# A change to a kernel

A Trainium2 kernel in raw Bass. Each change is traced through the code before it is run; then its result is given, and at the end why.

## The inputs

From the reference program:

~~~python
D_MODEL = 2048
BATCH = 1
SEQ = 256
DEPTH = 1
CTX_LEN = 256
GRID_W = 64
MIX_WIDTH = D_MODEL
MLSTM_HEAD_DIM = 128
MLSTM_HEADS = (MIX_WIDTH // 2) // MLSTM_HEAD_DIM
MLSTM_WIDTH = MLSTM_HEADS * MLSTM_HEAD_DIM
MLSTM_CHUNK = 128
DIFF_V_DIM = 128
DIFF_QK_DIM = DIFF_V_DIM // 2
DIFF_HEADS = (MIX_WIDTH - MLSTM_WIDTH) // DIFF_V_DIM
DIFF_WIDTH = DIFF_HEADS * DIFF_V_DIM
ROPE_FREQS = DIFF_QK_DIM // 4
ROPE_BASE = 10000.0
Q_BLOCK = 128
D_FF = 5632
CONV_W = 3
N_MOD = 6
EPS = 1e-6
OFF_MQ = 0
OFF_MK = MLSTM_WIDTH
OFF_MV = 2 * MLSTM_WIDTH
OFF_MO = 3 * MLSTM_WIDTH
OFF_MG = 4 * MLSTM_WIDTH
OFF_DQ = OFF_MG + 4 * MLSTM_HEADS
OFF_DK = OFF_DQ + DIFF_HEADS * 2 * DIFF_QK_DIM
OFF_DV = OFF_DK + DIFF_HEADS * 2 * DIFF_QK_DIM
IN_COLS = OFF_DV + DIFF_WIDTH
DEPTH_2 = 2
ROPE_THETA = 10000.0
GQA_HEADS = 8
GQA_KV_HEADS = 2
GQA_GROUP = GQA_HEADS // GQA_KV_HEADS
GQA_HEAD_DIM = 128
GQA_WIDTH = GQA_HEADS * GQA_HEAD_DIM
MLA_HEADS = 8
MLA_NOPE_DIM = 128
MLA_ROPE_DIM = 64
def setup_inputs(seed=0):
    out = dict(first_inputs(seed))
    for name, value in second_inputs(seed + 1).items():
        if name != "x":
            out[name + "_2"] = value
    return out
def setup_inputs(seed=0):
    import zlib
    import numpy as np
    out = dict(_drawn_inputs(seed))
    spreads = {}
    factors = {'g_pre_mix': 4.003,
     'g_post_mix': 3.4,
     'conv_qk_b': 8.0,
     'g_mlstm': 6.493,
     'lambda_q1': 8.0,
     'lambda_k1': 2.952,
     'lambda_q2': 2.944,
     'g_diff': 4.935,
     'g_pre_ffn': 2.818,
     'g_post_ffn': 3.78,
     'conv_ffn_b': 7.447,
     'ctx_2': 4.299,
     'b_ada_2': 8.0,
     'norm_g_2': 8.0,
     'q_gain_2': 8.0,
     'k_gain_2': 8.0,
     'cq_gain_2': 8.0,
     'ckv_gain_2': 8.0,
     'w_uq_2': 3.735,
     'final_g_2': 2.911}
    for name, (base, spread) in spreads.items():
        noise = np.random.default_rng([zlib.crc32(name.encode()), seed]).standard_normal(out[name].shape)
        drawn = base * np.exp(spread * noise) if base else spread * noise
        out[name] = __import__('jax').numpy.asarray(drawn.astype(out[name].dtype))
    for name, factor in factors.items():
        out[name] = (out[name] * factor).astype(out[name].dtype)
    return out
~~~

## The kernel

This version passes the check below. Parts that the changes do not touch are left out, as marked.

~~~python
import math
from contextlib import ExitStack
import numpy as np
import concourse.bass as bass
from concourse import mybir
F32 = mybir.dt.float32
F32R = mybir.dt.float32r
I32 = mybir.dt.int32
ACT = mybir.ActivationFunctionType
ALU = mybir.AluOpType
AX_X = mybir.AxisListType.X
P = 128
D = 2048
KT = D // P
LAT_TILES = (0, 1)
ALL_TILES = (0, 1, 2, 3)
CTX_TILES = (2, 3)
TOK = 4 * P
HEADS = 8
HD = 128
# ... lines 21 to 36 left out
C_IDENT, C_TRIU, C_TRIL = 0, 128, 256
# ... lines 38 to 44 left out
def host_constants():
# ... lines 46 to 49 left out
    lat, ctx = np.float32([1, 1, 0, 0, 1]), np.float32([0, 0, 1, 1, 1])
# ... lines 51 to 76 left out
    def __init__(self, kind, w, ktiles, col, width, tiles, lhs, act, dve, pe=None, pool=None, store=None):
        self.kind, self.w, self.ktiles, self.col, self.width = kind, w, ktiles, col, width
        self.tiles, self.lhs = tiles, lhs
# ... lines 80 to 135 left out
def build(nc, A):
    ctx = ExitStack()
    with ctx:
        def sem(name):
            return ctx.enter_context(nc.semaphore(name))
        BASE = 16512
        KB = 1024
# ... lines 143 to 147 left out
        def place(name, shape, at, dt=F32):
            return nc.alloc_sbuf_tensor_at(name, shape, dt, offset=at)
        bank = ctx.enter_context(nc.psum_tensor("bank", [P, 8 * 512], F32))
        banks = [bank[:, 512 * i:512 * i + 512] for i in range(8)]
# ... lines 152 to 168 left out
        ident = cst[:, C_IDENT:C_IDENT + P]
# ... lines 170 to 221 left out
        lat_lo = sem("lat_lo")
# ... lines 223 to 239 left out
        norm_split = sem("norm_split")
        t_pe = sem("t_pe")
        t_act = sem("t_act")
        t_dve = sem("t_dve")
        t_pool = sem("t_pool")
        a_prep = sem("a_prep")
# ... lines 246 to 251 stand in the diff
        a_exp = sem("a_exp")
        a_probs = sem("a_probs")
        a_tr = sem("a_tr")
        a_trcopy = sem("a_trcopy")
        a_pv = sem("a_pv")
        a_out = sem("a_out")
# ... lines 258 to 268 left out
        g_stored = [sem(f"g_stored{i}") for i in range(2)]
# ... lines 270 to 275 left out
        x_spill = nc.dram_tensor("x_spill", [2 * P, D], F32, kind="Internal").ap()
# ... lines 277 to 281 left out
        def stage(early=None, ready=None, fill=0, **engines):
            stage_count[0] += 1
            program.append(("stage", (early, ready, fill), engines))
# ... lines 285 to 375 left out
        def head_norms(dve, parts, stats, scratch, after=None):
# ... lines 377 to 503 left out
        stage(early={"act": s0_act_loads}, pool=s0_pool, pe=s0_pe, act=s0_act, dve=s0_dve)
# ... lines 505 to 521 left out
                    def act(e, g, i=i):
                        if i >= 2:
                            e.wait_ge(mod_out, i - 1)
                        e.activation(mrow[i % 2][0:4, :], banks[g.bank][0:4, :], ACT.Copy).then_inc(row_ready, 1)
# ... lines 526 to 534 left out
                    def dve(e, g, i=i, vec=vec, q=q):
                        e.wait_ge(mod_out, i + 1)
                        e.tensor_copy(modv[:, vec, 4 * q:4 * q + 4, :],
                                      banks[g.bank + 1][:, 8 * (i % 2):8 * (i % 2) + 8].rearrange("p (k c) -> p k c", c=2)
                                      ).then_inc(mod_evac_dve, 1)
# ... lines 540 to 545 left out
        def sum_groups(w, b, pair, blk, vec=None, both=0, row=None, gain=None):
            out = []
            for half in range(D // FMA_W):
# ... lines 549 to 555 left out
                turned = max(acc_used[a] for a in mine)
# ... lines 557 to 644 left out
        fill = {}
        n_seen = {"k": KT, "sq": 1, "res": 0}
# ... lines 647 to 651 left out
        def norm_join(group0, X, nt, z, tmp, hi, lo, gain, v_shift, v_scale, pre, late):
            kb = n_seen["k"]
# ... lines 654 to 659 left out
                def dve(e):
                    if q >= 2:
                        e.wait_ge(norm_tr, kb + 2 * q - 2)
                    for t in range(nt):
                        last = e.tensor_scalar(z[:, q % 2, t, :], X[:, t, 2 * P * q:2 * P * q + 2 * P], tiny[:, 56 + t:57 + t], None, ALU.mult)
                    last.then_inc(norm_rows, 1)
# ... lines 666 to 735 left out
            def pe(e, bank):
                e.wait_ge(lat_lo, n - 1)
                for t in range(len(tiles)):
                    mm = e.transpose(bank[:, P * t:P * t + P], X[:, t, P * k:P * k + P], ident)
                mm.then_inc(lat_tr, 1)
            def act(e, bank):
                e.wait_ge(lat_tr, n)
                e.activation(hi[:, k, 0:w], bank[:, 0:w], ACT.Copy, scale=vecT[:, scale + k:scale + k + 1]).then_inc(lat_hi, 1)
            def dve(e, bank):
                e.wait_ge(lat_hi, n)
                e.scalar_tensor_tensor(lo[:, k, 0:w], bank[:, 0:w], vecT[:, scale + k:scale + k + 1],
                                       hi[:, k, 0:w].bitcast(F32), ALU.mult, ALU.subtract).then_inc(lat_lo, 1)
# ... lines 748 to 750 left out
            def pe(e, bank):
                e.wait_ge(lat_lo, n - 1)
                for t in range(4):
                    mm = e.transpose(bank[:, P * t:P * t + P], X[:, t, :], ident)
                mm.then_inc(lat_tr, 1)
            def act(e, bank):
                e.wait_ge(lat_tr, n)
                e.activation(hi[:, :], bank[:, :], ACT.Copy).then_inc(lat_hi, 1)
            def dve(e, bank):
                e.wait_ge(lat_hi, n)
                e.tensor_tensor(lo[:, :], bank[:, :], hi[:, :].bitcast(F32), ALU.subtract).then_inc(lat_lo, 1)
            return pe, act, dve
        def turn_join(group0, X, tiles, hi, lo, order, held=0, more=None):
# ... lines 764 to 781 left out
                def act(e):
                    for i in (2 * q, 2 * q + 1):
                        e.wait_ge(cat_tr, base + i + 1)
                        e.activation(hi[:, 2 * order[q] + i % 2, 0:w], banks[b0 + i % 4][:, 0:w], ACT.Copy).then_inc(cat_hi_done, 1)
                return act
            def lo_dve(q):
                def dve(e):
                    for i in (2 * q, 2 * q + 1):
                        k = 2 * order[q] + i % 2
                        e.wait_ge(cat_hi_done, base + i + 1)
                        e.tensor_tensor(lo[:, k, 0:w], banks[b0 + i % 4][:, 0:w], hi[:, k, 0:w].bitcast(F32),
                                        ALU.subtract).then_inc(cat_lo_done, 1)
# ... lines 794 to 806 left out
            def turned(e):
# ... lines 808 to 810 left out
            def act(e, g):
                for j, t in enumerate(g.tiles):
                    if j % 2 == 0:
                        last = e.activation(dst(t), banks[g.bank + j][:, 0:g.width], func)
                last.then_inc(evac_act, 1)
            return act
        def dve_copies(dst):
            def dve(e, g):
                for j, t in enumerate(g.tiles):
                    if j % 2 == 1:
                        last = e.tensor_copy(dst(t), banks[g.bank + j][:, 0:g.width])
                last.then_inc(evac_dve, 1)
# ... lines 823 to 826 left out
            def act(e, g):
                for j, t in enumerate(g.tiles):
                    last = e.activation(dst(t), banks[g.bank + j][:, 0:g.width], ACT.Copy)
                last.then_inc(evac_act, 1)
            def dve(e, g):
                e.sem_inc(evac_dve, 1)
            return Group("A", w, ktiles, col, width, tiles, lhs, act, dve)
        a_items, a_heads, a_kheads = [0], [0], [0]
        def attention(nheads, qtiles, key_tiles, comps, scale, q_of, k_of, v_of, out_of, bufs, group=1, pool=None, extra={}, ahead=0, probs_free=None):
            qT, kT, Pb, PT = bufs
            nq, nk = len(qtiles), len(key_tiles)
            items = [(h, n) for h in range(nheads) for n in range(nq)]
            N = len(items)
            ib, hb, kb = a_items[0], a_heads[0], a_kheads[0]
# ... lines 841 to 844 left out
            keys = nk * P
# ... lines 846 to 849 left out
            if C == 2:
                q_bank, k_bank, scores_banks, turned, products = banks[7], banks[1], ((2, 3), (4, 5)), (0, 0), (6, 6)
            else:
                q_bank, k_bank, scores_banks, turned, products = banks[0], banks[1], ((2,), (3,)), (4, 5), (6, 7)
            lag = 3 - C
            def pe_prep(e, h):
                g = hb + h
                if new_k(h):
                    if h > 0:
                        e.wait_ge(a_kcopy, kidx(h))
                    for n, t in enumerate(key_tiles):
                        e.transpose(k_bank[:, P * n:P * n + P], k_of(h, t), ident)
                if h > 0:
                    e.wait_ge(a_qcopy, g)
                for n, t in enumerate(qtiles):
                    mm = e.transpose(q_bank[:, P * n:P * n + P], q_of(h, t), ident)
                mm.then_inc(a_prep, 1)
            def sbank(i, c):
                return banks[scores_banks[i % 2][c]]
            def pe_scores(e, i):
                h, n = items[i]
                gi = ib + i
                e.wait_ge(a_kcopy, kidx(h) + 1)
                e.wait_ge(a_qcopy, hb + h + 1)
                if i >= 2:
                    e.wait_ge(a_exp, gi - 1)
# ... lines 876 to 880 left out
                mm.then_inc(a_scores, 1)
            def pe_turn(e, i):
                gi = ib + i
                e.wait_ge(a_exp if C == 1 else a_probs, gi + 1)
# ... lines 885 to 889 left out
            def pe_pv(e, i):
# ... lines 891 to 893 left out
                if i >= lag:
                    e.wait_ge(a_out, gi - lag + 1)
# ... lines 896 to 899 left out
            def pe(e):
                for s in range(-3, N + 1):
                    if s in extra:
                        e.wait_ge(a_kcopy, kidx(items[min(s + 2, N - 1)][0]) + 1)
# ... lines 904 to 912 left out
            def act_kcopy(e, h):
                e.wait_ge(a_prep, hb + h + 1)
                if h >= 2 * group:
                    e.wait_ge(a_scores, ib + (h - group) * nq)
                e.activation(kT[:, kidx(h) % 2, 0:keys], k_bank[:, 0:keys], ACT.Copy).then_inc(a_kcopy, 1)
            def act_exp(e, i):
                gi = ib + i
                e.wait_ge(a_max, gi + 1)
                if i == 0 and probs_free is not None:
                    e.wait_ge(*probs_free)
# ... lines 923 to 927 left out
                last.then_inc(a_exp, 1)
            def stat(i, c, what, n=1):
                o = 72 + (i % 4) * 4 * C + what * C + c
                return tiny[:, o:o + n]
            def act_trcopy(e, i):
# ... lines 933 to 936 left out
                e.activation(PT[:, i % 2, 0:keys], banks[turned[i % 2]][:, 0:keys], ACT.Copy).then_inc(a_trcopy, 1)
# ... lines 938 to 950 left out
            def dve_qcopy(e, h):
                e.wait_ge(a_prep, hb + h + 1)
                if h >= 2:
                    e.wait_ge(a_scores, ib + (h - 1) * nq)
                last = e.tensor_scalar(qT[:, h % 2, 0:nq * P], q_bank[:, 0:nq * P], scale, None, ALU.mult)
                last.then_inc(a_qcopy, 1)
            def dve_max(e, i):
                e.wait_ge(a_scores, ib + i + 1)
                if i >= 4:
                    e.wait_ge(a_out, ib + i - 3)
# ... lines 961 to 963 left out
            def dve_probs(e, i):
                e.wait_ge(a_exp, ib + i + 1)
                if C == 1:
                    e.reciprocal(stat(i, 0, 2), stat(i, 0, 1)).then_inc(a_probs, 1)
# ... lines 968 to 970 left out
                e.scalar_tensor_tensor(Pb[:, i % 2, 0, 0:keys], Pb[:, i % 2, 1, 0:keys], stat(i, 0, 3),
                                       Pb[:, i % 2, 0, 0:keys], ALU.mult, ALU.add).then_inc(a_probs, 1)
            def dve_out(e, i):
                h, n = items[i]
                e.wait_ge(a_pv, ib + i + 1)
                e.wait_ge(a_probs, ib + i + 1)
                o = out_of(h, qtiles[n])
                e.tensor_scalar(o, banks[products[i % 2]][:, 0:P], stat(i, 0, 2), None, ALU.mult).then_inc(a_out, 1)
            def dve(e):
                for s in range(-3, N + 1):
                    if 0 <= s + 3 < N and items[s + 3][1] == 0:
                        dve_qcopy(e, items[s + 3][0])
                    if s in extra:
                        extra[s][2](e, k_bank)
                    if 0 <= s + 2 < N:
                        dve_max(e, s + 2)
                    if 0 <= s + 1 < N:
                        dve_probs(e, s + 1)
                    if 0 <= s - 1 < N:
                        dve_out(e, s - 1)
                    for n in range(ahead):
                        if s == N - 2 * (ahead - n) + 1:
# ... lines 993 to 1044 stand in the diff
                    e.wait_ge(a_trcopy, ib + i - 1)
                for j in range(len(span_of(i)[0])):
                    mm = e.transpose(banks[turned[i % 2]][:, P * j:P * j + P], Pb[:, i % 2, P * j:P * j + P], ident)
                mm.then_inc(a_tr, 1)
            def pe_pv(e, i):
                tiles = span_of(i)[0]
                e.wait_ge(a_trcopy, ib + i + 1)
                if i >= 2:
                    e.wait_ge(a_out, ib + i - 1)
                for j, t in enumerate(tiles):
                    mm = e.matmul(banks[products[i % 2]][:, 0:P], PT[:, i % 2, P * j:P * j + P], v_of(items[i][0], t),
# ... lines 1056 to 1064 stand in the diff
                        pe_turn(e, s)
                    if 0 <= s - 1 < N:
                        pe_pv(e, s - 1)
            def stat(i, what):
                o = 72 + 4 * (i % 4) + what
                return tiny[:, o:o + 1]
# ... lines 1071 to 1076 stand in the diff
                             bias=stat(i, 0), accum_out=stat(i, 1)).then_inc(a_exp, 1)
            def act_trcopy(e, i):
                keys = span_of(i)[2]
                e.wait_ge(a_tr, ib + i + 1)
                if i >= 2:
# ... lines 1082 to 1094 stand in the diff
                    e.wait_ge(a_out, ib + i - 3)
                e.reduce_max(stat(i, 0), banks[score_banks[i % 2]][:, 0:span_of(i)[2]], AX_X, negate=True).then_inc(a_max, 1)
            def dve_sums(e, i):
                e.wait_ge(a_exp, ib + i + 1)
# ... lines 1099 to 1121 stand in the diff
        mods = mod_groups(w_mod, b_mod, 0, [(0, 0), (1, 1)])
        w_ada, b_ada = A["w_ada_2"], A["b_ada_2"]
        sums_mix = sum_groups(w_mod, b_mod, 0, 2, row=0, gain=A["g_post_mix"][0])
        rows_mix = n_rows[0]
        sums_ffn = sum_groups(w_mod, b_mod, 0, 3, vec=3) + sum_groups(w_mod, b_mod, 0, 4, vec=4)
        sums_post = sum_groups(w_mod, b_mod, 0, 5, row=1, gain=A["g_post_ffn"][0])
        rows_ffn = n_rows[0]
# ... lines 1129 to 1134 left out
        hT_hi = place("b1_hT_hi", [P, KT, TOK], H0, F32R)
        hT_lo = place("b1_hT_lo", [P, KT, TOK], H0 + 32 * KB, F32R)
        junk1 = place("b1_junk", [P, D], W0 + 32 * KB)
        tmp1 = place("b1_tmp", [P, 4, TOK], W0 + 40 * KB)
        xT = place("b1_xT", [P, KT, TOK], H0 + 32 * KB)
# ... lines 1140 to 1149 left out
            def dve(e):
                e.tensor_scalar(x1[:, t, :], x1[:, t, :], tiny[:, 56 + t:57 + t], None, ALU.mult).then_inc(norm_x, 1)
# ... lines 1152 to 1163 left out
        def start_copy(k0):
            def act(e):
                for k in range(k0, k0 + 2):
                    e.wait_ge(norm_tr, k + 1)
                    e.activation(xT[:, k, :], banks[2 + k % XB][:, :], ACT.Copy).then_inc(norm_copy, 1)
            return act
        def start_scales(q):
            def dve(e):
                sc = modv[:, 1, QK * q:QK * q + QK, :]
                g = vecT[:, V_GMIX + QK * q:V_GMIX + QK * q + QK].unsqueeze(2).broadcast_to([P, QK, 2])
                e.wait_ge(mod_evac_dve, 2 * q + 2)
                e.scalar_tensor_tensor(sc, sc, 1.0, g, ALU.add, ALU.mult).then_inc(norm_mod, 1)
# ... lines 1176 to 1193 left out
        def start_split(k):
            def dve(e):
# ... lines 1196 to 1200 left out
                e.tensor_tensor(hT_lo[:, k, :], tmp1[:, k % 4, :], hT_hi[:, k, :].bitcast(F32),
                                ALU.subtract).then_inc(norm_split, 1)
            return dve
        def start_wait(k):
            def pe(e):
                e.wait_ge(norm_split, k + 2)
# ... lines 1207 to 1310 left out
        mq = place("b1_mq", [P, 8, 256], W0 + 16 * KB)
# ... lines 1312 to 1316 left out
        def conv_evac(g, w_at, b_at, ntile_feat, feat0, dst, ntok):
# ... lines 1318 to 1320 left out
            def act_part(e, g):
                for j in range(4):
                    f = feat0 + j
                    e.activation(dst[:, j, :], banks[g.bank + j][:, 0:ntok], ACT.Identity,
                                 bias=vecT[:, b_at + f:b_at + f + 1],
                                 scale=vecT[:, w_at + ntile_feat + f:w_at + ntile_feat + f + 1]).then_inc(conv_in, 1)
# ... lines 1327 to 1343 left out
            def act(e, g):
                ap(e, g)
                e.wait_ge(conv_in, 4 * n + 4)
                e.sem_inc(evac_act, 1)
# ... lines 1348 to 1374 left out
            def act(e, g):
                for j in (0, 2):
                    last = e.activation(mv[:, j, 4 * q:4 * q + 4, 0:HD],
                                        banks[g.bank + j][:, :].rearrange("p (h d) -> p h d", d=HD), ACT.Copy)
                last.then_inc(evac_act, 1)
            def dve(e, g):
                for j in (1, 3):
                    last = e.tensor_copy(mv[:, j, 4 * q:4 * q + 4, 0:HD],
                                         banks[g.bank + j][:, :].rearrange("p (h d) -> p h d", d=HD))
                last.then_inc(evac_dve, 1)
            return Group("A", w_in, KT, 2048 + 512 * q, 512, ALL_TILES, lhs1, act, dve)
        def act_only(dst, func):
            def act(e, g):
                for j, t in enumerate(g.tiles):
                    last = e.activation(dst(t), banks[g.bank + j][:, 0:g.width], func)
                last.then_inc(evac_act, 1)
            def dve(e, g):
                e.wait_ge(unit_used, g.units[-1] + 1)
                e.sem_inc(evac_dve, 1)
# ... lines 1394 to 1406 left out
            def act(e):
                for h in range(HEADS):
                    last = e.activation(o1[:, 0, HD * h:HD * h + HD], o1[:, t, 1024 + HD * h:1024 + HD * h + HD], ACT.Square,
                                        accum_out=tiny[:, 8 * t + h:8 * t + h + 1])
                last.then_inc(diff_sq, 1)
                e.wait_ge(diff_sq, t + 1)
# ... lines 1413 to 1418 left out
            def dve(e):
                e.wait_ge(aux_landed, n_aux_gd)
                for h in range(h0, h0 + 4):
                    x = o1[:, t, 1024 + HD * h:1024 + HD * h + HD]
                    last = e.scalar_tensor_tensor(x, x, tiny[:, 16 + 8 * t + h:17 + 8 * t + h], gdb[:, :], ALU.mult, ALU.mult)
                chain(e, "dve", last)
# ... lines 1425 to 1485 left out
            def dve(e):
                e.tensor_tensor(f[:, :, sh:P], a_[:, :, sh:P], a_[:, :, 0:P - sh], ALU.max)
                e.tensor_copy(f[:, :, 0:sh], a_[:, :, 0:sh])
                e.tensor_tensor(b[:, :, 0:P - sh], b_[:, :, 0:P - sh], b_[:, :, sh:P], ALU.max)
                chain(e, "dve", e.tensor_copy(b[:, :, P - sh:P], b_[:, :, P - sh:P]))
# ... lines 1491 to 1555 left out
            def pe(e):
                e.wait_ge(t_dve, g_dve + n)
# ... lines 1558 to 1606 left out
        def m_pe(e):
# ... lines 1608 to 1610 left out
            def a(i):
                h, d = chain_of(i)
                c0, c1, a_, b_ = CH[d]
                keys, gates = banks[7 * (i % 2)], banks[1 + i % 2]
# ... lines 1615 to 1660 left out
        def m_act(e):
            def keys(i):
# ... lines 1663 to 1666 left out
                for j, (src, factor) in enumerate(((0, faded[:, d, 0]), (1, col[:, d, 1]), (0, faded[:, d, 1]),
                                                   (1, faded[:, d, 2]), (2, col[:, d, 2]))):
                    last = e.activation(kw[:, i % 2, j, :], banks[7 * (i % 2)][:, P * src:P * src + P], ACT.Copy,
                                        scale=factor[:, h:h + 1])
# ... lines 1671 to 1681 left out
            def c(i):
# ... lines 1683 to 1686 left out
                for j in range(2):
                    last = e.activation(ti[:, i % 2, j, :], banks[6][:, 129 * j:129 * j + 129], ACT.Copy,
                                        scale=col[:, d, 5 + j, h:h + 1])
# ... lines 1690 to 1765 left out
        stage(fill=SPLIT_SLOTS, pe=m_pe, act=m_act, pool=m_pool, dve=m_dve)
# ... lines 1767 to 1810 left out
            def act(e):
                for n, (t, h) in enumerate(halves):
                    e.wait_ge(norm_res, rb + n + 1)
                    chain(e, "act", e.activation(junk[:, :], out[:, t, 1024 * h:1024 * h + 1024], ACT.Square,
                                                 accum_out=tiny[:, 8 + n:9 + n]))
                e.sem_inc(norm_sq, 1)
# ... lines 1817 to 1923 left out
        load2, need2 = residual_load(X2, x_spill, gate2, 1, rows_ffn)
# ... lines 1925 to 1956 left out
        def layer(l, RA, RB, X, pre_norm, prev, late):
            last = l == 1
            tag = f"l{l}"
            qt = LAT_TILES if last else ALL_TILES
            nq = len(qt)
# ... lines 1962 to 1991 left out
                def act(e, g):
                    for j, t in enumerate(g.tiles):
                        if j % 2 == 0:
                            last = e.activation(dst(t), banks[g.bank + j][:, 0:g.width], ACT.Copy)
                    chain(e, "act", last)
                    squares(e, g, stat, parts)
# ... lines 1998 to 2018 left out
            for i, (c, dcol) in enumerate(((1536, 0), (2048, 512), (3648, 1024), (4160, 1536))):
                n = n_gst[0]
                n_gst[0] += 1
                def g_act(e, g, i=i, n=n):
                    if n >= 2:
                        e.wait_ge(g_stored[n % 2], 16 * (n // 2))
# ... lines 2025 to 2030 left out
                def g_pool(e, g, n=n, dcol=dcol):
                    e.wait_ge(evac_act, g.number + 1)
                    e.dma_start(g_spill[0:P * nq, dcol:dcol + 512].rearrange("(t p) d -> p t d", p=P),
                                gst[n % 2][:, :, :]).then_inc(g_stored[n % 2], 16)
# ... lines 2035 to 2061 left out
                def dve(e):
                    for x, y in heads:
                        last = e.scalar_tensor_tensor(x, x, y, gain, ALU.mult, ALU.mult)
                    chain(e, "dve", last)
# ... lines 2066 to 2082 left out
            def lat_scale(i0, i1):
                def act(e):
                    e.wait_ge(lat_rs, rs_now)
                    e.wait_ge(evac_dve, kr_group.number + 1)
                    for i in range(i0, i1):
                        x_ = cq[:, i, :] if i < nq else ckv[:, i - nq, :]
                        e.activation(x_, x_, ACT.Copy, scale=y_l[:, i:i + 1]).then_inc(lat_scaled, 1)
# ... lines 2090 to 2092 left out
            def in_hooks(steps):
# ... lines 2094 to 2101 left out
                work += [heads_scale(qs[4 * i:4 * i + 4], qg[:, :]) for i in range(2 * nq)]
                for t in LAT_TILES:
# ... lines 2104 to 2113 left out
            n_gst_now = n_gst[0]
            def gates_stored(e):
                e.wait_ge(g_stored[0], 16 * (n_gst_now // 2))
            gemms(gs, sums_g0 + sums_l1[0] if not last else sums_g1, then=gates_stored,
                  hosts=None if last else [(5, 15), (24, 19), (46, 15), (65, 13)],
                  hooks=in_hooks, ready=ready_norm, prev=prev, fill=3, late=late)
            kr_hi = place(tag + "_kr_hi", [P, TOK], RB + 60 * KB, F32R)
            kr_lo = place(tag + "_kr_lo", [P, TOK], RB + 62 * KB, F32R)
# ... lines 2122 to 2141 stand in the diff
            qr_dup = [o[:, t, 1024:2048].rearrange("p (h c d) -> p h c d", c=2, d=64) for t in range(nq)]
            vm = place(tag + "_vm", [P, 4, HEADS * HD], RA + 32 * KB)
            sc1 = place(tag + "_rs1", [P, 256], RB + 56 * KB)
            sc2 = place(tag + "_rs2", [P, 256], RB + 57 * KB)
            mla_scale = 192.0 ** -0.5
            def q_nope(h0):
                def act(e, g):
                    for j in range(4):
                        last = e.activation(qn[:, h0 + j, :], banks[g.bank + j][:, 0:P * nq], ACT.Copy, scale=mla_scale)
                    last.then_inc(evac_act, 1)
                def dve(e, g):
                    e.sem_inc(evac_dve, 1)
                g = Group("B", A["w_uq_2"][l], 4, 0, 512, qt, (cqT_hi, cqT_lo), act, dve)
                g.pick = (192, 0, HD, h0, 4)
                return g
            def q_rope():
                def act(e, g):
                    for j, t in enumerate(g.tiles):
# ... lines 2160 to 2165 left out
                def dve(e, g):
                    e.sem_inc(evac_dve, 1)
# ... lines 2168 to 2172 left out
                def act(e, g):
                    for j in range(4):
                        last = e.activation(k_hi[:, h0 + j, :], banks[g.bank + j][:, :], ACT.Copy)
                        last.then_inc(k_hi_done, 1)
                    e.wait_ge(k_hi_done, kn)
                    e.sem_inc(evac_act, 1)
                def dve(e, g):
                    for j in range(4):
                        e.wait_ge(k_hi_done, kn - 3 + j)
                        last = e.tensor_tensor(k_lo[:, h0 + j, :], banks[g.bank + j][:, :], k_hi[:, h0 + j, :].bitcast(F32),
                                               ALU.subtract)
                    last.then_inc(evac_dve, 1)
# ... lines 2185 to 2197 left out
            def qr_hooks(steps):
                hooks = {"pe": {}, "act": {}, "dve": {}, "pool": {}}
                parts = []
                for t in LAT_TILES:
# ... lines 2202 to 2204 left out
                    parts.append(lambda e, t=t: chain(e, "dve", e.tensor_copy(qr_dup[t][:, :, 1, :], qr_dup[t][:, :, 0, :])))
                hook(hooks, "dve", main_units(steps, 1, uq_group), qr_ready)
                for n, part in enumerate(parts):
                    hook(hooks, "dve", main_units(steps, 1 + n, uq_group), part)
                return hooks
            if last:
                gemms(gs, hooks=qr_hooks)
# ... lines 2212 to 2220 stand in the diff
                e.wait_ge(g_stored[1], 16 * (n_gst_now // 2))
                aux_dmas(e, [(gl[:, :, :], g_spill[0:P * nq, :].rearrange("(t p) d -> p t d", p=P))])
            n_gl = n_seen["gl"] = n_seen.get("gl", 0) + nq
            def gl_gate(e):
                gl_pool(e)
                e.wait_ge(aux_landed, need2)
# ... lines 2227 to 2236 stand in the diff
            n_gate = 1 if last else 2
            load_gate = gate_load(gate, 4 if last else 2, n_gate, rows_l1 if last else rows_l0)
            Xr = place(tag + "_Xr", [P, nq, D], RA)
            yt = place(tag + "_yt", [P, 512], RA + 48 * KB)
            need3 = aux_total(2)
            def res_pool(e):
                load_gate(e)
                turned(e)
# ... lines 2245 to 2250 left out
            rj = place(tag + "_rj", [P, 512], RA + 52 * KB)
            zf = place("fin_z", [P, 2, D], RA + 16 * KB) if last else None
            n_res = n_seen.setdefault("out", 0)
            n_seen["out"] += 4 * nq
            def res_act(i):
                def act(e, g):
                    for j, t in enumerate(g.tiles):
                        e.wait_ge(res_out, n_res + nq * i + j + 1)
# ... lines 2259 to 2262 left out
            def res_dve(i):
                def dve(e, g):
# ... lines 2265 to 2268 left out
                    for j, t in enumerate(g.tiles):
                        chain(e, "dve", e.tensor_tensor(yt[:, :], banks[g.bank + j][:, :], gate[:, t // 2, c], ALU.mult))
                        e.tensor_tensor(Xr[:, t, c], Xr[:, t, c], yt[:, :], ALU.add).then_inc(res_out, 1)
                        e.wait_ge(res_out, n_res + nq * i + j + 1)
# ... lines 2273 to 2277 left out
                def dve(e):
                    c = slice(512 * i, 512 * i + 512)
                    for t in LAT_TILES:
                        x_ = e.tensor_tensor(zf[:, t, c], Xr[:, t, c], fg_[:, c], ALU.mult)
                    chain(e, "dve", x_)
# ... lines 2283 to 2287 left out
            join, ready_cat, turned = turn_join(gs[0], o, qt, c_hi, c_lo, list(range(8)), more=loads_at)
# ... lines 2289 to 2292 left out
            if not last:
# ... lines 2294 to 2296 left out
                def spill(e):
                    e.wait_ge(res_out, n_res + 4 * nq)
# ... lines 2299 to 2306 left out
            def fin_act(e):
                e.wait_ge(fin_out, 1)
                for h in range(2):
                    c = slice(1024 * h, 1024 * h + 1024)
                    e.activation(zf[:, 1, c], zf[:, 1, c], ACT.Copy, scale=tiny[:, 61:62]).then_inc(fin_act_out, 1)
# ... lines 2312 to 2356 left out
        def walk(e, who, do_gemms, split=None):
            n_bar = 0
            pending = False
            for at, (kind, how, what) in enumerate(program):
# ... lines 2361 to 2363 left out
                else:
# ... lines 2365 to 2368 left out
                    early, ready, ahead = how
# ... lines 2370 to 2382 left out
                    barrier(e, who, n_bar, wait=who != "pe" or ready is None)
        block = ctx.enter_context(nc.Block())
        @block.sync
        def _(sp):
# ... lines 2387 to 2419 left out
        def act_split(e, g, j):
# ... lines 2421 to 2426 left out
            e.activation(slot(w_hi[u % SPLIT_SLOTS], g.width), slot(raw[s % RAW_SLOTS], g.width),
                         ACT.Copy).then_inc(hi_ready, 1)
# ... lines 2429 to 2434 left out
        def _(act):
# ... lines 2436 to 2451 left out
        def _(dve):
            walk(dve, "dve", lambda e, ph: split_and_leave(e, "dve", ph, dve_split, dve_leave, ph.side), dve_split)
        @block.gpsimd
        def _(pool):
# ... lines 2456 to 2503 left out
        def _(pe):
# ... lines 2505 to 2554 left out
~~~

## The check

Each version is built for the chip and then run in the instruction-level simulator with its race detector on. The run must end, and the outputs must be finite and agree with the reference within bounds. A version can fail by a data race, a semaphore race, a deadlock, NaN or inf, wrong values, a read of memory that it has not written, or a refusal by the build. The simulator fills memory that was never written with NaN and refuses most reads of bytes that still belong to an earlier tile.

## Change 1, to the kernel above

~~~diff
--- before.py
+++ after.py
@@ -246,6 +246,7 @@
         a_kcopy = sem("a_kcopy")
         a_qcopy = sem("a_qcopy")
         a_qhi = sem("a_qhi")
+        a_khi = sem("a_khi")
         k_hi_done = sem("k_hi_done")
         a_scores = sem("a_scores")
         a_max = sem("a_max")
@@ -993,52 +994,93 @@
                             fill["dve"](e, n)
             stage(fill=ahead, pe=pe, act=act, dve=dve, pool=pool or (lambda e: None))
         a_splits = [0]
-        def latent_attention(qtiles, keys_of, qn, qr_of, k_hi, k_lo, kr_hi, kr_lo, v_of, out_of, bufs, gated, pool):
-            q_hi, q_lo, qr, Pb, PT = bufs
-            nq = len(qtiles)
-            items = [(h, n) for h in range(HEADS) for n in range(nq)]
-            N = len(items)
+        def queries_nope_rope(nq, qn, qr_of, q_hi, q_lo, qr, k_hi, k_lo, kr_hi, kr_lo):
             ib, hb, sb = a_items[0], a_heads[0], a_splits[0]
-            a_items[0] += N
-            a_heads[0] += HEADS
-            a_splits[0] += HEADS
             w = nq * P
-            q_bank, score_banks, turned, products = banks[0], (2, 3), (4, 5), (6, 7)
-            def span_of(i):
-                tiles = keys_of(qtiles[items[i][1]])
-                return tiles, slice(P * tiles[0], P * tiles[-1] + P), P * len(tiles)
-            def pe_prep(e, h):
+            q_bank = banks[0]
+            def pe(e, h):
                 if h > 0:
                     e.wait_ge(a_qcopy, hb + h)
-                for n, t in enumerate(qtiles):
-                    mm = e.transpose(q_bank[:, P * n:P * n + P],
-                                     qr_of(h, t), ident)
+                for n in range(nq):
+                    mm = e.transpose(q_bank[:, P * n:P * n + P], qr_of(h, n), ident)
                 mm.then_inc(a_prep, 1)
-            def act_prep(e, h):
+            def act(e, h):
                 if h >= 2:
                     e.wait_ge(a_scores, ib + (h - 1) * nq)
                 e.activation(q_hi[:, h % 2, 0:w], qn[:, h, 0:w], ACT.Copy)
                 e.wait_ge(a_prep, hb + h + 1)
                 e.activation(qr[:, h % 2, 0:w], q_bank[:, 0:w], ACT.Copy).then_inc(a_qhi, 1)
-            def dve_prep(e, h):
+            def dve(e, h):
                 e.wait_ge(a_qhi, sb + h + 1)
                 low = qr[64:128, h % 2, 0:w]
                 e.tensor_tensor(low, q_bank[64:128, 0:w], low.bitcast(F32), ALU.subtract)
                 e.tensor_tensor(q_lo[:, h % 2, 0:w], qn[:, h, 0:w], q_hi[:, h % 2, 0:w].bitcast(F32),
                                 ALU.subtract).then_inc(a_qcopy, 1)
-            def pe_scores(e, i):
-                h, n = items[i]
-                _, c, keys = span_of(i)
-                b = banks[score_banks[i % 2]][:, 0:keys]
-                r = slice(P * n, P * n + P)
-                e.wait_ge(a_qcopy, hb + h + 1)
-                if i >= 2:
-                    e.wait_ge(a_exp, ib + i - 1)
+            def scores(e, b, h, r, c):
                 e.matmul(b, q_hi[:, h % 2, r], k_hi[:, h, c], start=True, stop=False)
                 e.matmul(b, q_hi[:, h % 2, r], k_lo[:, h, c], start=False, stop=False)
                 e.matmul(b, q_lo[:, h % 2, r], k_hi[:, h, c], start=False, stop=False)
                 e.matmul(b, qr[:, h % 2, r], kr_hi[:, c], start=False, stop=False)
-                e.matmul(b, qr[:, h % 2, r], kr_lo[:, c], start=False, stop=True).then_inc(a_scores, 1)
+                return e.matmul(b, qr[:, h % 2, r], kr_lo[:, c], start=False, stop=True)
+            return pe, act, dve, scores
+        def queries_grouped(nq, q_of, k_of, scale, q_hi, q_lo, k_hi, k_lo, k_free):
+            ib, hb, sb, kb = a_items[0], a_heads[0], a_splits[0], a_kheads[0]
+            a_kheads[0] += HEADS // 4
+            w = nq * P
+            q_bank, k_bank = banks[0], banks[1]
+            def pe(e, h):
+                if h % 4 == 0:
+                    if h > 0:
+                        e.wait_ge(lat_lo, k_free)
+                    for t in ALL_TILES:
+                        e.transpose(k_bank[:, P * t:P * t + P], k_of(h // 4, t), ident)
+                if h > 0:
+                    e.wait_ge(a_qcopy, hb + h)
+                for n in range(nq):
+                    mm = e.transpose(q_bank[:, P * n:P * n + P], q_of(h, n), ident)
+                mm.then_inc(a_prep, 1)
+            def act(e, h):
+                e.wait_ge(a_prep, hb + h + 1)
+                if h % 4 == 0:
+                    e.activation(k_hi[:, h // 4, :], k_bank[:, :], ACT.Copy).then_inc(a_khi, 1)
+                if h >= 2:
+                    e.wait_ge(a_scores, ib + (h - 1) * nq)
+                e.activation(q_hi[:, h % 2, 0:w], q_bank[:, 0:w], ACT.Copy, scale=scale).then_inc(a_qhi, 1)
+            def dve(e, h):
+                if h % 4 == 0:
+                    e.wait_ge(a_khi, kb + h // 4 + 1)
+                    e.tensor_tensor(k_lo[:, h // 4, :], k_bank[:, :], k_hi[:, h // 4, :].bitcast(F32), ALU.subtract).then_inc(a_kcopy, 1)
+                e.wait_ge(a_qhi, sb + h + 1)
+                e.scalar_tensor_tensor(q_lo[:, h % 2, 0:w], q_bank[:, 0:w], scale, q_hi[:, h % 2, 0:w].bitcast(F32),
+                                       ALU.mult, ALU.subtract).then_inc(a_qcopy, 1)
+            def scores(e, b, h, r, c):
+                e.matmul(b, q_hi[:, h % 2, r], k_hi[:, h // 4, c], start=True, stop=False)
+                e.matmul(b, q_hi[:, h % 2, r], k_lo[:, h // 4, c], start=False, stop=False)
+                return e.matmul(b, q_lo[:, h % 2, r], k_hi[:, h // 4, c], start=False, stop=True)
+            return pe, act, dve, scores
+        def layer_attention(qtiles, keys_of, queries, v_of, out_of, bufs, gated=None, pool=None, extra={}, ahead=0, probs_free=None):
+            prep_pe, prep_act, prep_dve, scores = queries
+            Pb, PT = bufs
+            nq = len(qtiles)
+            items = [(h, n) for h in range(HEADS) for n in range(nq)]
+            N = len(items)
+            ib, hb, kb = a_items[0], a_heads[0], a_kheads[0]
+            a_items[0] += N
+            a_heads[0] += HEADS
+            a_splits[0] += HEADS
+            score_banks, turned, products = (2, 3), (4, 5), (6, 7)
+            def span_of(i):
+                tiles = keys_of(qtiles[items[i][1]])
+                return tiles, slice(P * tiles[0], P * tiles[-1] + P), P * len(tiles)
+            def new_head(s):
+                return 0 <= s + 4 < N and items[s + 4][1] == 0
+            def pe_scores(e, i):
+                h, n = items[i]
+                _, c, keys = span_of(i)
+                e.wait_ge(a_qcopy, hb + h + 1)
+                if i >= 2:
+                    e.wait_ge(a_exp, ib + i - 1)
+                scores(e, banks[score_banks[i % 2]][:, 0:keys], h, slice(P * n, P * n + P), c).then_inc(a_scores, 1)
             def pe_turn(e, i):
                 e.wait_ge(a_exp, ib + i + 1)
                 if i >= 2:
@@ -1056,9 +1098,12 @@
                                   start=j == 0, stop=j == len(tiles) - 1)
                 mm.then_inc(a_pv, 1)
             def pe(e):
-                for s in range(-3, N + 1):
-                    if 0 <= s + 3 < N and items[s + 3][1] == 0:
-                        pe_prep(e, items[s + 3][0])
+                for s in range(-4, N + 1):
+                    if s in extra:
+                        e.wait_ge(a_kcopy, kb - 1 if items[max(s, 0)][0] < 4 else kb)
+                        extra[s][0](e, banks[1])
+                    if new_head(s):
+                        prep_pe(e, items[s + 4][0])
                     if 0 <= s + 2 < N:
                         pe_scores(e, s + 2)
                     if 0 <= s < N:
@@ -1071,6 +1116,8 @@
             def act_exp(e, i):
                 keys = span_of(i)[2]
                 e.wait_ge(a_max, ib + i + 1)
+                if i == 0 and probs_free is not None:
+                    e.wait_ge(*probs_free)
                 if i >= 2:
                     e.wait_ge(a_tr, ib + i - 1)
                 e.activation(Pb[:, i % 2, 0:keys], banks[score_banks[i % 2]][:, 0:keys], ACT.Exp,
@@ -1082,13 +1129,18 @@
                     e.wait_ge(a_pv, ib + i - 1)
                 e.activation(PT[:, i % 2, 0:keys], banks[turned[i % 2]][:, 0:keys], ACT.Copy).then_inc(a_trcopy, 1)
             def act(e):
-                for s in range(-3, N + 1):
-                    if 0 <= s + 3 < N and items[s + 3][1] == 0:
-                        act_prep(e, items[s + 3][0])
+                for s in range(-4, N + 1):
                     if 0 <= s + 1 < N:
                         act_exp(e, s + 1)
+                    if s in extra:
+                        extra[s][1](e, banks[1])
                     if 0 <= s < N:
                         act_trcopy(e, s)
+                    if new_head(s):
+                        prep_act(e, items[s + 4][0])
+                    for n in range(ahead):
+                        if s == N - 2 * (ahead - n):
+                            fill["act"](e, n)
             def dve_max(e, i):
                 e.wait_ge(a_scores, ib + i + 1)
                 if i >= 4:
@@ -1099,23 +1151,32 @@
                 e.reciprocal(stat(i, 2), stat(i, 1)).then_inc(a_probs, 1)
             def dve_out(e, i):
                 h, n = items[i]
-                if i == 0:
+                o = out_of(h, qtiles[n])
+                product = banks[products[i % 2]][:, 0:P]
+                if i == 0 and gated is not None:
                     e.wait_ge(aux_landed, gated[1])
                 e.wait_ge(a_pv, ib + i + 1)
                 e.wait_ge(a_probs, ib + i + 1)
-                e.scalar_tensor_tensor(out_of(h, qtiles[n]), banks[products[i % 2]][:, 0:P], stat(i, 2), gated[0](h, qtiles[n]),
-                                       ALU.mult, ALU.mult).then_inc(a_out, 1)
+                if gated is not None:
+                    e.scalar_tensor_tensor(o, product, stat(i, 2), gated[0](h, qtiles[n]), ALU.mult, ALU.mult).then_inc(a_out, 1)
+                else:
+                    e.tensor_scalar(o, product, stat(i, 2), None, ALU.mult).then_inc(a_out, 1)
             def dve(e):
-                for s in range(-3, N + 1):
-                    if 0 <= s + 3 < N and items[s + 3][1] == 0:
-                        dve_prep(e, items[s + 3][0])
+                for s in range(-4, N + 1):
+                    if s in extra:
+                        extra[s][2](e, banks[1])
                     if 0 <= s + 2 < N:
                         dve_max(e, s + 2)
                     if 0 <= s + 1 < N:
                         dve_sums(e, s + 1)
                     if 0 <= s - 1 < N:
                         dve_out(e, s - 1)
-            stage(pe=pe, act=act, dve=dve, pool=pool)
+                    if new_head(s):
+                        prep_dve(e, items[s + 4][0])
+                    for n in range(ahead):
+                        if s == N - 2 * (ahead - n) + 1:
+                            fill["dve"](e, n)
+            stage(fill=ahead, pe=pe, act=act, dve=dve, pool=pool or (lambda e: None))
         w_mod, b_mod = A["w_mod"][0], A["b_mod"]
         x1 = place("b1_x", [P, 4, D], W0)
         x_dram, ctx_dram = A["x"][0], A["ctx"][0]
@@ -2122,20 +2183,19 @@
             pieces = [turn_piece(cq, qt, k_, cqT_hi, cqT_lo, V_CQ[l]) for k_ in range(4)]
             pieces += [turn_piece(ckv, ALL_TILES, k_, ckT_hi, ckT_lo, V_CKV[l]) for k_ in range(4)]
             pieces.append(rows_piece(ckv_kr[:, :, 512:640], kr_hi, kr_lo))
-            FIRST = 6
+            FIRST = 6 if last else 0
+            keys_of = lambda t: ALL_TILES if t in LAT_TILES else CTX_TILES
             T = RB + 42 * KB
-            bufs = (place(tag + "_gqT", [P, 2, TOK], T), place(tag + "_gkT", [P, 2, TOK], T + 4 * KB),
-                    place(tag + "_gP", [P, 2, 1, TOK], T + 8 * KB), place(tag + "_gPT", [P, 2, TOK], T + 12 * KB))
-            def gqa(qtiles, ktiles, extra={}, ahead=0, probs_free=None):
-                attention(HEADS, qtiles, ktiles, 1, HD ** -0.5,
-                          lambda h, t: q[:, t, HD * h:HD * h + HD],
-                          lambda h, t: k[:, t, HD * (h // 4):HD * (h // 4) + HD],
-                          lambda h, t: v[:, t, HD * (h // 4):HD * (h // 4) + HD],
-                          lambda h, t: o[:, t, HD * h:HD * h + HD], bufs, group=4, extra=extra, ahead=ahead, probs_free=probs_free)
-            gqa(LAT_TILES, ALL_TILES, {FIRST + n: p for n, p in enumerate(pieces)}, 3 if last else 0,
-                (g_stored[1], 16 * (n_gst_now // 2)))
-            if not last:
-                gqa(CTX_TILES, CTX_TILES, {}, 3)
+            gbufs = (place(tag + "_gq_hi", [P, 2, TOK], T, F32R), place(tag + "_gq_lo", [P, 2, TOK], RA + 4 * KB, F32R),
+                     place(tag + "_gk_hi", [P, 2, TOK], T + 4 * KB, F32R), place(tag + "_gk_lo", [P, 2, TOK], RA + 12 * KB, F32R))
+            queries = queries_grouped(nq, lambda h, n: q[:, n, HD * h:HD * h + HD],
+                                      lambda hk, t: k[:, t, HD * hk:HD * hk + HD], HD ** -0.5, *gbufs, n_seen["lat"])
+            layer_attention(qt, keys_of, queries,
+                            lambda h, t: v[:, t, HD * (h // 4):HD * (h // 4) + HD],
+                            lambda h, t: o[:, t, HD * h:HD * h + HD],
+                            (place(tag + "_gP", [P, 2, TOK], T + 8 * KB), place(tag + "_gPT", [P, 2, TOK], T + 12 * KB)),
+                            extra={FIRST + n: p for n, p in enumerate(pieces)}, ahead=3,
+                            probs_free=(g_stored[1], 16 * (n_gst_now // 2)))
             k_hi = place(tag + "_k_hi", [P, HEADS, TOK], RB, F32R)
             k_lo = place(tag + "_k_lo", [P, HEADS, TOK], RB + 16 * KB, F32R)
             qn = place(tag + "_qn", [P, HEADS, P * nq], RB + 32 * KB)
@@ -2212,9 +2272,9 @@
             else:
                 gemms(gs, sums_l1[1][0:1], hosts=[(2, 12)], hooks=qr_hooks)
             T = RA + 48 * KB
-            bufs2 = (place(tag + "_mq_hi", [P, 2, TOK], T, F32R), place(tag + "_mq_lo", [P, 2, TOK], T + 4 * KB, F32R),
-                     place(tag + "_mqr", [P, 2, TOK], RB + 56 * KB, F32R),
-                     place(tag + "_mP", [P, 2, TOK], T + 8 * KB), place(tag + "_mPT", [P, 2, TOK], T + 12 * KB))
+            mq = (place(tag + "_mq_hi", [P, 2, TOK], T, F32R), place(tag + "_mq_lo", [P, 2, TOK], T + 4 * KB, F32R),
+                  place(tag + "_mqr", [P, 2, TOK], RB + 56 * KB, F32R))
+            mbufs = (place(tag + "_mP", [P, 2, TOK], T + 8 * KB), place(tag + "_mPT", [P, 2, TOK], T + 12 * KB))
             gl = place(tag + "_gl", [P, nq, D], R0 + 4 * KB * RAW_SLOTS)
             need2 = aux_total(1)
             def gl_pool(e):
@@ -2227,10 +2287,11 @@
                 for t in range(nq):
                     e.tensor_tensor(o[:, t, 0:1024], o[:, t, 0:1024], gl[:, t, 0:1024], ALU.mult).then_inc(gl_done, 1)
                 e.wait_ge(gl_done, n_gl)
-            latent_attention(qt, lambda t: ALL_TILES if t in LAT_TILES else CTX_TILES, qn, lambda h, t: o[:, t, 1024 + HD * h:1024 + HD * h + HD], k_hi, k_lo, kr_hi, kr_lo,
-                             lambda h, t: vm[:, t, HD * h:HD * h + HD],
-                             lambda h, t: o[:, t, 1024 + HD * h:1024 + HD * h + HD], bufs2,
-                             (lambda h, t: gl[:, t, 1024 + HD * h:1024 + HD * h + HD], need2), gl_gate)
+            queries = queries_nope_rope(nq, qn, lambda h, n: o[:, n, 1024 + HD * h:1024 + HD * h + HD], *mq, k_hi, k_lo, kr_hi, kr_lo)
+            layer_attention(qt, keys_of, queries,
+                            lambda h, t: vm[:, t, HD * h:HD * h + HD],
+                            lambda h, t: o[:, t, 1024 + HD * h:1024 + HD * h + HD], mbufs,
+                            gated=(lambda h, t: gl[:, t, 1024 + HD * h:1024 + HD * h + HD], need2), pool=gl_gate)
             c_hi = place(tag + "_cat_hi", [P, KT, P * nq], RB, F32R)
             c_lo = place(tag + "_cat_lo", [P, KT, P * nq], RB + 8 * KB * nq, F32R)
             gate = place(tag + "_gate", [P, 1 if last else 2, D], RA + 32 * KB)
~~~

### Trace

**Step 1. The diff in order.**
- One new semaphore, `a_khi`.
- `latent_attention` is split. `queries_nope_rope` keeps the latent query preparation on `banks[0]`. `queries_grouped` is new on `banks[0]` and `banks[1]`, with `a_khi`, `a_kcopy`, `a_qhi`, `a_qcopy`, `lat_lo`. `layer_attention` holds the shared loop.
- The loops start at -4 and new heads use `s + 4`. Preparation moves to the end of the ACT and DVE steps.
- `extra`, `ahead`, `probs_free` and an optional `gated` enter the shared loop.
- `FIRST` becomes 0 in layer 0 and stays 6 in the last layer.
- The grouped call gets split buffers at `T`, `RA + 4 KB`, `T + 4 KB`, `RA + 12 KB`. The two `gqa` calls become one.
- The latent call uses the shared loop with renamed tiles.

**Step 2. The shared loop, layer 0.** Here nq = 4, N = 32.
- s = -4: PE transposes the four k tiles into `banks[1]` and the four q tiles into `banks[0]`, then `a_prep` +1. ACT writes `k_hi[:, 0]` and `q_hi[:, 0]`. DVE writes `k_lo` and `q_lo`.
- s = -2: `pe_scores` of item 0 waits `a_qcopy >= hb + 1`.
- s = 0: piece 0 and head 1's preparation are issued. Head 1's PE part waits `a_qcopy >= hb + 1`, which head 0 supplies.
- s = 12: head 4's preparation is issued. All nine pieces (s = 0 to 8) lie before it.
- s = 24: head 7, the last one. Its ACT part waits `a_scores >= ib + 24`; item 23's scores were issued at s = 21.

The loop order itself closes no cycle here. The semaphore targets need their own count.

**Step 3. Can the scores read a half-written query?** `q_lo` is written by DVE after `a_qhi`, and its instruction carries `a_qcopy`. `pe_scores` waits `e.wait_ge(a_qcopy, hb + h + 1)`. Because DVE waited on ACT's increment first, both halves are covered. `k_lo` precedes `q_lo` on DVE, which the Trainium skill's page on PSUM calls a strict FIFO queue. Reuse of slot h % 2 is held by `a_scores >= ib + (h - 1) * nq`.

**Step 4. Which value does the new key semaphore reach?** `a_khi` is declared in this diff and incremented in one place only: `e.activation(k_hi[:, h // 4, :], ...).then_inc(a_khi, 1)`, guarded by `h % 4 == 0`. Layer 0 gives it 1 at head 0 and 2 at head 4. Layer 1 would give 3 and 4.

The DVE wait is `e.wait_ge(a_khi, kb + h // 4 + 1)` with `kb = a_kheads[0]`. `a_kheads` is the counter of the old `attention`, which counts `a_kcopy`. That function is still present with its `C == 2` branch, built for the two-component attention of the first block. Its ACT part increments `a_kcopy` once per new key head, and its scores wait `a_kcopy >= kidx(h) + 1`.

With 8 heads and group 1 in the first block, `a_kheads[0]` would be 8 when layer 0 is built. The update line of `a_kheads` and the first block's call are left out. If they are as the waits require, the target is 8 + 0 + 1 = 9 while `a_khi` stands at 1. DVE then stops at head 0 of layer 0, `a_qcopy` never moves, and PE stops at `pe_scores` of item 0. The count fits `a_kcopy`, whose value carries over, but not a semaphore born at 0.

**Step 5. The `banks[1]` wait at head 4, last layer.** This does not rest on the same left-out lines. Here nq = 2, N = 16, `FIRST = 6`, so the nine pieces sit at s = 6 to 14.

Head 4 starts at item 8, hence is prepared at s = 4. Its PE part begins with `e.wait_ge(lat_lo, k_free)`, and `k_free` is `n_seen["lat"]` evaluated after the list `pieces` was built. Each piece's `n` is taken at construction, and each piece's DVE ends with `.then_inc(lat_lo, 1)`.

The line updating `n_seen["lat"]` is left out, but the pieces' own waits `lat_lo >= n - 1` need n to rise by one per piece. With 9 pieces per layer the target is 18, and layer 0 leaves 9. The other nine increments come from pieces that PE issues at s = 6 and later, behind the wait at s = 4. PE would wait on its own later instructions. This is a cycle. In layer 0 the same wait is sound, since s = 12 lies behind s = 8.

**Step 6. The pieces' wait on `a_kcopy`.** In the last layer at s = 6, `items[6][0]` is 3, so the wait is `kb - 1`, meaning only the first key head. Yet head 4's keys went into `banks[1]` at s = 4. PE at s = 5 waits for `a_trcopy` of item 4, which ACT issues before its preparation, so nothing printed orders the s = 6 piece after the second key copy. A race is possible there, but only past the wait of step 5.

**Step 7. Other counters.** Here `kb` in `layer_attention` is read after `queries_grouped` added 2, so `kb - 1` is one finished key head; right for layer 0 at s = 0 to 8. `a_splits` and `a_qhi` both advance 8 per call, grouped and latent alike, and `a_qhi` is raised nowhere else that is printed. These agree.

**Step 8. Operands and space.** The new DVE ops take one PSUM input and one SBUF input, and all outputs are 4-byte in SBUF. `T` to `T + 16 KB` ends at RB + 58 KB, below `kr_hi` at RB + 60 KB. Whether RA + 4 to 8 KB and RA + 12 to 16 KB are free rests on left-out placements. The score group starts with `start=True` and ends with `stop=True`, 512 columns at most, one bank.

**Step 9. Weighing.** The earliest expected stop is DVE in layer 0 on `a_khi`, whose target includes key heads that never raised it. Behind it stands the `lat_lo` cycle in layer 1 at s = 4. The possible race of step 6 comes after both. Each stop leans on a left-out counter line, but the two are independent and both hold on every schedule. The forecast is a hang.

Verdict before the run: it deadlocks (chance of passing: 4 in 100).

### Result

The version deadlocked.

~~~text
DeadlockException: Deadlock detected!
simulate(): machine quiescent with 29 timeline(s) still parked — deadlock:
  core 0 I-11619: parked on SemWait { wait: SyncWait { sync_type: semaphore, id: 179, ant_name: Some("a_khi"), wait_mode: sem_ge_imm, wait_value: Some(9), wait_reg: None }, receive_overhead_ns: 7 }
  core 0 I-14142: parked on SemWait { wait: SyncWait { sync_type: semaphore, id: 125, ant_name: Some("stage_done"), wait_mode: sem_ge_imm, wait_value: Some(28), wait_reg: None }, receive_overhead_ns: 8 }
  core 0 I-1891: parked on SemWait { wait: SyncWait { sync_type: semaphore, id: 108, ant_name: Some("lo_ready"), wait_mode: sem_ge_imm, wait_value: Some(561), wait_reg: None }, receive_overhead_ns: 0 }
[cut]
~~~

## Trying a fix

Step 4 found this: I-11619 waits for `a_khi` at 9, which is `kb + h // 4 + 1` with `kb` 8, and `stage_done` waits behind. The repair counts `a_khi` separately and also mends the last layer's `lat_lo` and `a_kcopy` waits from steps 5 and 6.

~~~diff
--- before.py
+++ after.py
@@ -994,5 +994,5 @@
                             fill["dve"](e, n)
             stage(fill=ahead, pe=pe, act=act, dve=dve, pool=pool or (lambda e: None))
-        a_splits = [0]
+        a_splits, a_ksplits = [0], [0]
         def queries_nope_rope(nq, qn, qr_of, q_hi, q_lo, qr, k_hi, k_lo, kr_hi, kr_lo):
             ib, hb, sb = a_items[0], a_heads[0], a_splits[0]
@@ -1025,6 +1025,7 @@
             return pe, act, dve, scores
         def queries_grouped(nq, q_of, k_of, scale, q_hi, q_lo, k_hi, k_lo, k_free):
-            ib, hb, sb, kb = a_items[0], a_heads[0], a_splits[0], a_kheads[0]
+            ib, hb, sb, kb, ks = a_items[0], a_heads[0], a_splits[0], a_kheads[0], a_ksplits[0]
             a_kheads[0] += HEADS // 4
+            a_ksplits[0] += HEADS // 4
             w = nq * P
             q_bank, k_bank = banks[0], banks[1]
@@ -1032,4 +1033,5 @@
                 if h % 4 == 0:
                     if h > 0:
+                        e.wait_ge(a_kcopy, kb + h // 4)
                         e.wait_ge(lat_lo, k_free)
                     for t in ALL_TILES:
@@ -1049,5 +1051,5 @@
             def dve(e, h):
                 if h % 4 == 0:
-                    e.wait_ge(a_khi, kb + h // 4 + 1)
+                    e.wait_ge(a_khi, ks + h // 4 + 1)
                     e.tensor_tensor(k_lo[:, h // 4, :], k_bank[:, :], k_hi[:, h // 4, :].bitcast(F32), ALU.subtract).then_inc(a_kcopy, 1)
                 e.wait_ge(a_qhi, sb + h + 1)
@@ -1101,5 +1103,5 @@
                 for s in range(-4, N + 1):
                     if s in extra:
-                        e.wait_ge(a_kcopy, kb - 1 if items[max(s, 0)][0] < 4 else kb)
+                        e.wait_ge(a_kcopy, kb - 1 if items[min(s + 3, N - 1)][0] < 4 else kb)
                         extra[s][0](e, banks[1])
                     if new_head(s):
@@ -2190,5 +2192,6 @@
                      place(tag + "_gk_hi", [P, 2, TOK], T + 4 * KB, F32R), place(tag + "_gk_lo", [P, 2, TOK], RA + 12 * KB, F32R))
             queries = queries_grouped(nq, lambda h, n: q[:, n, HD * h:HD * h + HD],
-                                      lambda hk, t: k[:, t, HD * hk:HD * hk + HD], HD ** -0.5, *gbufs, n_seen["lat"])
+                                      lambda hk, t: k[:, t, HD * hk:HD * hk + HD], HD ** -0.5, *gbufs,
+                                      n_seen["lat"] - (len(pieces) if last else 0))
             layer_attention(qt, keys_of, queries,
                             lambda h, t: v[:, t, HD * (h // 4):HD * (h // 4) + HD],
~~~

The `a_khi` targets become 1 and 2, then 3 and 4, the counts ACT supplies. In the last layer head 4 takes `banks[1]` after the first `a_kcopy`, and pieces from s = 6 wait for the second, so neither waits on a later instruction. The `lat` count per piece is likely one. The main risk is the split buffers at RA + 4 KB and RA + 12 KB, whose neighbours are left out, so a pass is likelier than not, but not sure. Chance of passing: 62 in 100.

The patched version passed the check.

The passing run confirms the six hunks together in the simulator; the patched version was not run on a chip. The separate `a_khi` base removes the wait that the messages report and keeps the change whole. The hunks for `lat_lo` and for the pieces' `a_kcopy` wait were not tested alone. PE's added `e.wait_ge(a_kcopy, kb + h // 4)` likely repeats order, since its `a_qcopy` waits follow the same DVE queue.

## Why change 1 failed

The rule comes from the code: a target of a semaphore counts that semaphore's own increments. Before the change the grouped heads went through `attention`, whose key waits sat on `a_kcopy`, the semaphore that its key copies raised in every call, so the carried base and the count belonged together. A chip would hang too, since the Trainium skill's page on hangs names an unsatisfiable semaphore wait as a cause.

The trace in hindsight. The forecast was right, and step 4 decided it. It rested on left-out lines, the update of `a_kheads` and the first block's call; the message's wait value settles that the base was 8. Step 5's cycle rests on the left-out update of `n_seen["lat"]` and was not reached in the failing run; the patched version lowers that target in the last layer. Step 6's race was not reached either; the patched version picks the wait by `items[min(s + 3, N - 1)][0]`, which gives `kb` from s = 5 there. Step 8 left the RA space open; the patched version keeps those placements and passes.

To carry over. When a new semaphore takes over one step of a shared protocol, check that its wait base counts only its own increments, at the first call and with the totals left by earlier callers. When a wait is added, or the pieces that raise its semaphore are moved, recount for each layer whether any increment it counts needs work that the waiting queue issues only after the wait.
